# A change to a kernel

A Trainium2 kernel in raw Bass. Each change is traced through the code before it is run; then its result is given, and at the end why.

## The inputs

From the reference program:

~~~python
D_MODEL = 1024
BATCH = 1
SEQ = 512
DEPTH = 2
N_META = 16
N_A_LAYERS = DEPTH // 2
N_B_LAYERS = DEPTH - N_A_LAYERS
NORM_EPS = 1e-6
GDN_QK_HEADS = 8
GDN_V_HEADS = 16
GDN_DK = 128
GDN_DV = 128
GDN_CONV = 4
GDN_CHUNK = 64
GDN_QK_W = GDN_QK_HEADS * GDN_DK
GDN_V_W = GDN_V_HEADS * GDN_DV
GDN_CONV_W = 2 * GDN_QK_W + GDN_V_W
GDN_IN_W = GDN_CONV_W + GDN_V_W + 2 * GDN_V_HEADS
MLA_HEADS = 16
MLA_NOPE = 128
MLA_ROPE = 64
MLA_V = 128
MLA_Q_RANK = 256
MLA_KV_RANK = 128
MLA_QK = MLA_NOPE + MLA_ROPE
MLA_V_W = MLA_HEADS * MLA_V
MLA_IN_W = MLA_Q_RANK + MLA_V_W
ROPE_THETA = 10000.0
Q_BLOCK = 128
DEPTH_2 = 1
CTX_LEN = 256
GRID_W = 64
EPS = 1e-6
MIX_WIDTH = D_MODEL
GLA_WIDTH = MIX_WIDTH // 2
DIFF_WIDTH = MIX_WIDTH - GLA_WIDTH
GLA_HEADS = 4
GLA_DV = GLA_WIDTH // GLA_HEADS
GLA_DK = GLA_DV // 2
GLA_QK = GLA_HEADS * GLA_DK
GLA_GATE_RANK = 16
GLA_GATE_NORM = 16.0
GLA_CHUNK = 64
DIFF_HEADS = 4
DIFF_DV = DIFF_WIDTH // DIFF_HEADS
DIFF_DH = DIFF_DV // 2
def setup_inputs(seed=0):
    out = dict(first_inputs(seed))
    for name, value in second_inputs(seed + 1).items():
        if name != "x":
            out[name + "_2"] = value
    return out
def setup_inputs(seed=0):
    import zlib
    import numpy as np
    out = dict(_drawn_inputs(seed))
    spreads = {}
    factors = {'post_norm': 2.68,
     'gdn_out_norm': 2.867,
     'kv_norm': 4.585,
     'kv_latent_norm': 3.91,
     'mla_q_latent_norm': 8.0,
     'ctx_2': 2.813,
     'b_mod_2': 7.285,
     'norm1_g_2': 8.0,
     'gla_gate_up_2': 3.482,
     'gla_gate_bias_2': 8.0,
     'gla_norm_g_2': 8.0,
     'diff_q_norm_g_2': 8.0,
     'diff_k_norm_g_2': 8.0,
     'diff_lambda_q_2': 64.0,
     'diff_lambda_k_2': 8.0,
     'diff_norm_g_2': 64.0,
     'norm2_g_2': 8.0}
    for name, (base, spread) in spreads.items():
        noise = np.random.default_rng([zlib.crc32(name.encode()), seed]).standard_normal(out[name].shape)
        drawn = base * np.exp(spread * noise) if base else spread * noise
        out[name] = __import__('jax').numpy.asarray(drawn.astype(out[name].dtype))
    for name, factor in factors.items():
        out[name] = (out[name] * factor).astype(out[name].dtype)
    return out
~~~

## The kernel

This version passes the check below. Parts that the changes do not touch are left out, as marked.

~~~python
from contextlib import ExitStack
import concourse.bass as bass
import numpy as np
from concourse import mybir
F32 = mybir.dt.float32
ALU = mybir.AluOpType
ACT = mybir.ActivationFunctionType
AX = mybir.AxisListType
P = 128
D = 1024
KD = D // P
SEQ = 512
# ... lines 13 to 19 left out
QK_HEADS, V_HEADS = 8, 16
# ... lines 21 to 24 left out
MATS = 2 * NCH
# ... lines 26 to 117 left out
REUSED = {
# ... lines 119 to 121 left out
    "xm_d": ("silu", 32), "te": ("r_d", 8), "dnln": ("dt_d", 8),
# ... lines 123 to 125 left out
 "gde": ("invP", 48), "kdd_d": ("invT", 104), "snap_d": ("conv", 32),
# ... lines 127 to 130 left out
    "gsil": ("h_out", 16), "gfin": ("hn0", 8), "fs_d": ("mx", 64), "sqa_d": ("msq", 8), "gsum": ("vec_tr", 1), "fp_d": ("pn", 64), "fv_d": ("pt", 64), "ft_d": ("tr", 64),
# ... lines 132 to 145 left out
def two_blocks(nc, t):
    ctx = ExitStack()
    with ctx:
# ... lines 149 to 153 left out
        res = sb("res", KD * L)
# ... lines 155 to 208 left out
        pre = [scr[:, k * (L + 3):(k + 1) * (L + 3)] for k in range(2)]
# ... lines 210 to 215 left out
        R = [scr[:, a + k * 2 * L:a + (k + 1) * 2 * L] for k in range(8)]
# ... lines 217 to 222 left out
        Ub = [R[5][0:C], res[0:C, 2 * L:4 * L]]
# ... lines 224 to 226 left out
        T64 = res[0:64, 4 * L:4 * L + MATS * 64]
# ... lines 228 to 230 left out
        knat = scr[0:C, a + 18 * L:a + 18 * L + NCH * P]
        a += 18 * L + NCH * P
        oraw = scr[:, a:a + 2 * L]
        r2 = scr[:, a + 2 * L:a + 4 * L]
        assert a + 4 * L <= SCR_N
        vnat = big[0:C, V_HEADS * L:V_HEADS * L + 12 * P]
        modrow = big[:, V_HEADS * L + 12 * P + 512:V_HEADS * L + 12 * P + 512 + 6 * P]
        Sst = [hn_all[:, KD * L + 512 + k * 256:KD * L + 768 + k * 256] for k in range(2)]
        tbuf = hn_all[0:C, KD * L + 1024:KD * L + 1280]
        vkb = hn_all[0:C, KD * L + 1280:KD * L + 1536]
        hcb = [hn_all[0:C, KD * L + x:KD * L + x + 60].rearrange("p (k c h) -> p k c h", k=5, h=2) for x in (1536, 1620)]
        gl = hn_all[:, KD * L + 1600:KD * L + 1612]
        vnb = [big[0:C, V_HEADS * L + 1536 + k * 256:V_HEADS * L + 1792 + k * 256] for k in range(2)]
        def mat(ap, m):
            return ap[:, m * C:(m + 1) * C]
        ROWS = [slice(0, B32), slice(B32, 2 * B32), slice(2 * B32, C)]
        def blk(ap, m, r, q):
            return ap[r, m * C + q.start:m * C + q.stop]
        def blks(ap, r, q):
            return ap.rearrange("p (m n) -> p m n", m=MATS)[r, :, q]
        HAB = "ab"
        OUT_MEANS = ("ms0a", "ms0b", "ms1a", "ms1b")
        SCAN_SIDE = ("v1a", "v1b", "z0a", "z0b", "z1a", "z1b")
        EARLY = 12
        EARLY_ROWS = ("w0a", "w0b", "w1a", "w1b")
        LAST_SIDE = ("z1a", "z1b", "w1a", "w1b")
        def beside(i, l, part):
            nxt = i + 1 < QK_HEADS
            def q(name, a, b):
                if nxt:
                    return [(name, i + 1, a, b)]
                row = {"qa": ("w0a", 0), "qb": ("w0a", 6), "ka": ("w0b", 0), "kb": ("w0b", 6)}[name]
                return [(row[0], i, row[1] + 3 * a // 4, row[1] + 3 * b // 4)]
            v0 = lambda h, a, b: [("v0" + h, i + 1, a, b)] if nxt else [("z0" + h, i, a, b)]
            g = lambda name: [(name, i + 1, 0, 1)] if nxt else []
            own = lambda name: [(name, i, 0, 1)]
            out = lambda name: [(name, i - 1, 0, 1)] if i > 0 else []
            return {(1, 0): q("qa", 0, 4) + own("v0na"), (1, 1): q("qa", 4, 8) + own("m0") + own("v0nb"),
                    (2, 0): q("qb", 0, 4) + out("ms0a") + own("v1na"), (2, 1): q("qb", 4, 8) + out("ms0b") + own("v1nb"),
                    (3, 0): q("ka", 0, 4) + g("g0a") + own("m1") + out("ms1a"), (3, 1): q("ka", 4, 8) + g("g0b") + out("ms1b"),
                    (4, 0): q("kb", 0, 4) + g("g1a") + own("kna"), (4, 1): q("kb", 4, 8) + g("g1b") + own("knb"),
                    (5, 0): v0("a", 0, 4), (5, 1): v0("a", 4, 8), (6, 0): own("m2") + v0("b", 0, 4),
                    (6, 1): v0("b", 4, 8) + own("mt")}[l, part]
        def scan_side(i):
            if i + 1 == QK_HEADS:
# ... lines 276 to 282 stand in the diff
                for part_ in range(2):
                    SIDE += [(x, n_) for x, n_, _, b_ in beside(i_, l_, part_)
                             if b_ == (KD if x in DENSE else EARLY if x in EARLY_ROWS else 1)]
            SIDE += scan_side(i_)
        SIDE += [(x, QK_HEADS - 1) for x in OUT_MEANS]
        SIDES = len(SIDE)
        assert SIDES == GDN_SIDES
        NUMBER = {x: k + 1 for k, x in enumerate(SIDE)}
# ... lines 291 to 297 stand in the diff
                BANK[x_] = 5
            elif x_[0] == "mt":
                BANK[x_], small_ = 3, 1
            else:
                BANK[x_] = 3 + small_ % 3
                small_ += 1
        def side_no(name, n):
            return NUMBER[name, n]
        def side_bank(name, n):
            return BANK[name, n]
        def before(name, n):
            k = side_no(name, n) - 2
            while k >= 0 and BANK[SIDE[k]] != BANK[name, n]:
                k -= 1
            return SIDE[k] if k >= 0 else None
        def gate_no(name, n):
            return 5 * n + 2 * int(name[1]) + HAB.index(name[2]) + 1
        names = """const_in vec_in x_in vec_tr vec_ev x_tr x_ev c_act sq0_done ms0 rstd0 hn0 ba_mm ba_ev gate_gc
            s0 s1 s2 wm_in side_mm side_ev conv silu sq_d r_d gincl_d dperm dsc dtr dnsq
            dmin_d dt_d qk_d kk oss dnr lam_e nprep attn_d gscan invA invB invP invT ks_d t_d w_d vn_d vk_d ds_d
            st_d o_d oe_d sqo_d sso r2_d og_d act_chain dve_chain act_g dve_g go0 go1 go2 go3 gout
            gout_ev go_sq go_acc go_ms go_rstd gres mres act_chain2 dve_chain2 msq mms mrstd mhn md_in md_mm
            krt krf krr lat latsq lms lrs latn mh0 mh1 pj pev ex sc mx pn pt tr pv ogm zs act_chain3 dve_chain3
            cx_in ii0 ii1 ii2 ii3 small_in tab2_in dat doe osr glog_e gln gdx knat2_d gds gexp_in gexp gqk
            gpair gmask gattn mix_d wo_in0 wo_in1 wo_mm x1_d sq3_d ms3 rs3_d mt3_d xm2_d fi0 fi1 fi_mm hid_d
            sg_d fo0 fo1 fo_mm xo_d xo_tr ob_d out_st go_t csil_z rev rr km_d h_out h_in""".split()
        s = {n: sem(n) for n in names}
        s.update({n: s[old] for n, (old, _) in REUSED.items()})
        def up(name, n):
            return s[name], n + REUSED.get(name, (None, 0))[1] + (name in CREDITED)
        def credit(eng, names):
            for name in names:
                eng.sem_inc(s[name], 1)
        spill = nc.dram_tensor("h_spill", (P, KD * L), F32, kind="Internal").ap()
        w_gdn = t["gdn_w_in"][0].rearrange("(k p) n -> p k n", p=P)
        w_mod = t["w_mod_2"][0].rearrange("(k p) n -> p k n", p=P)
        def wslot(k, n, kt=KD):
            return slot[k][:, 0:kt * n].rearrange("p (k n) -> p k n", k=kt)
        act_link = dve_link = None
        block = ctx.enter_context(nc.Block())
        def gemm_out_load(sp, m):
            wv = t["gdn_w_out"][0].rearrange("(k p) n -> p k n", p=P)
            sp.dma_start(wslot(m % 4, P, 16), wv[:, :, m * P:(m + 1) * P]).then_inc(s["go%d" % (m % 4)], 16)
        def gemm_out_pe(pe, src, banks, early, late):
# ... lines 342 to 415 left out
                nc.vector.tensor_tensor(h[:, m, :], h[:, m, :], gtmp[:, m, 0:width], ALU.add).then_inc(s[n + "res"], 1)
# ... lines 417 to 465 left out
        PIECES = [(0, "z"), (0, "ka"), (0, "kb"), (0, "v0"), (0, "v1"), (0, "vm"), (0, "qn"), (0, "qr")]
        for h_ in range(1, MLA_HEADS):
            PIECES += [(h_, "z"), (h_, "qn"), (h_, "qr"), (h_, "ka"), (h_, "kb")]
# ... lines 469 to 474 left out
        def piece_bank(n):
# ... lines 476 to 478 left out
            return {"z": 7, "qn": 6, "qr": 7, "ka": 6, "kb": 7, "v0": 6, "v1": 7, "vm": 6}[kind]
# ... lines 480 to 522 left out
        def mla_pe(pe):
# ... lines 524 to 551 left out
            def piece(h, kind, part=None):
# ... lines 553 to 558 left out
                if last and part != 1:
                    if kind == "qn" and h >= 2:
                        pe.wait_ge(*up("ogm", h - 1))
                    elif PIECES[last - 1][1] == "qr":
# ... lines 563 to 572 left out
                elif kind in ("qn", "qr"):
# ... lines 574 to 576 left out
                elif kind in ("ka", "kb"):
                    x = slice(0, KEYS[1]) if kind == "ka" else slice(KEYS[1], L)
                    ins = mm(PS[:, b_, 0:x.stop - x.start], wkv_pair(p)[:, j, 0:P], ckv[:, x], start=True, stop=True)
                elif kind == "vm":
# ... lines 581 to 596 left out
            for kind in ("ka", "kb", "v0", "v1", "vm"):
# ... lines 598 to 602 left out
            def score(n, q):
# ... lines 604 to 606 left out
                elif n > 0:
# ... lines 608 to 638 left out
            for n in range(MLA_HEADS):
# ... lines 640 to 661 left out
                if nxt:
                    piece(n + 1, "qr")
                    piece(n + 1, "ka")
# ... lines 665 to 669 left out
                if nxt:
                    piece(n + 1, "kb")
# ... lines 672 to 708 left out
        def mla_act(act):
# ... lines 710 to 734 left out
            def piece(h, kind):
# ... lines 736 to 742 left out
                elif kind == "qn":
                    ins = A(qn_b[j], PS[:, b_, :], ACT.Copy)
                elif kind in ("ka", "kb"):
                    x = slice(0, KEYS[1]) if kind == "ka" else slice(KEYS[1], L)
                    ins = A(kn_b[j][:, x], PS[:, b_, 0:x.stop - x.start], ACT.Copy)
                elif kind == "vm":
# ... lines 749 to 770 left out
            for kind in ("z", "ka", "kb", "v0", "v1", "vm", "qn"):
                piece(0, kind)
            for n in range(MLA_HEADS):
# ... lines 774 to 785 left out
                if nxt:
                    piece(n + 1, "ka")
                turned(n, 0)
                if nxt:
                    piece(n + 1, "kb")
# ... lines 791 to 986 left out
        halves_ = [("tile", 31 + k_ // 2, 4 * (k_ % 2), 4 * (k_ % 2) + 4) for k_ in range(20)]
# ... lines 988 to 1007 left out
        for x_ in ORDER:
            if x_[0] == "tile" and x_[3] == KD:
                begun_ += 1
            if x_[0] == "merge_a":
                MERGE_BANK.append(2 + (begun_ + 1) % 2)
                MERGE_TE.append(begun_)
                MERGE_NEXT[begun_ + 1] = x_[1] + 1
# ... lines 1015 to 1017 left out
        for x_ in ORDER:
            PAIR_USES += {"lam": lambda x: [("lam", 0, "lam_d", 1)], "glog": lambda x: [("glog", x[1], "glog_e", x[1] + 1)],
# ... lines 1020 to 1025 left out
                      "perm": lambda x: [("perm", x[1], "drope", 2 * x[1] + 2)]}.get(x_[0], lambda x: [])(x_)
        masked_, copied_ = 1, 0
        for k_, x_ in enumerate(PAIR_USES):
            if x_[0] == "lv":
                if LV[x_[1]][1] < 5:
                    masked_ += 1
                    PAIR_USES[k_] = x_ + ("gmask", masked_)
                else:
                    copied_ += 1
                    PAIR_USES[k_] = x_ + ("gcopy", copied_)
        PAIR_AT = {x_[0:2]: k_ for k_, x_ in enumerate(PAIR_USES)}
# ... lines 1037 to 1102 left out
        def b2_pe(pe):
# ... lines 1104 to 1108 left out
            def tile(n, ka, kb):
# ... lines 1110 to 1112 left out
                if ka == 0:
# ... lines 1114 to 1120 left out
                for k in range(ka, kb):
# ... lines 1122 to 1126 left out
                    elif kind in ("gq", "gr", "dq"):
# ... lines 1128 to 1135 left out
                if kb == KD:
# ... lines 1137 to 1388 left out
        def b2_act(act):
# ... lines 1390 to 1406 left out
            def tile(n, ka, kb):
                if kb < KD:
# ... lines 1409 to 1416 left out
                elif kind == "gv":
                    ins = A(gv[:, m, idx * 256:(idx + 1) * 256], PS[:, b, 0:256], ACT.Copy)
                elif kind == "gq":
                    ins = A(gq[:, idx, :], PS[:, b, :], ACT.Copy, scale=0.125)
                elif kind == "gr":
# ... lines 1422 to 1424 left out
                elif kind == "dq":
# ... lines 1426 to 1849 left out
        def _(sp):
# ... lines 1851 to 1891 left out
            sp.dma_start(spill, res[:, :]).then_inc(s["h_out"], 16)
            used("kb", 0)
            qk_weights(1)
            used("v1b", 0)
            v_weights(1)
            for i in range(QK_HEADS):
# ... lines 1898 to 1901 left out
                if i + 2 < QK_HEADS:
                    used("kb", i + 1)
                    qk_weights(i + 2)
                if i + 1 < QK_HEADS:
                    used("m2", i)
                    mod_weights(i + 1, 0)
                if i + 2 < QK_HEADS:
                    used("v1b", i + 1)
                    v_weights(i + 2)
                if i + 2 == QK_HEADS:
                    used("kb", i + 1)
                    gemm_out_load(sp, 0)
                    used("v1b", i + 1)
                    gemm_out_load(sp, 1)
                if i + 1 < QK_HEADS:
                    used("z1b", i)
                    z_weights(i + 1)
            used("m2", QK_HEADS - 1)
            gemm_out_load(sp, 3)
            used("z1b", QK_HEADS - 1)
# ... lines 1922 to 1925 left out
            sp.wait_ge(*up("h_out", 16))
# ... lines 1927 to 1931 left out
        def _(pe):
# ... lines 1933 to 1958 left out
            for k in range(KD):
                pe.wait_ge(*up("hn0", k + 1))
# ... lines 1961 to 1971 left out
            def gate_sums():
                pe.wait_ge(*up("ba_ev", 1))
                mm(PS[0:C, 0, 0:96], const("incl", C), GV[:, K_G * 96:K_G * 96 + 96], start=True, stop=True)
                mm(PS[0:C, 1, 0:96], ones[0:C, 0:C], GV[:, K_G * 96:K_G * 96 + 96], start=True, stop=True)\
                    .then_inc(s["gate_gc"], 1)
# ... lines 1977 to 2003 left out
            def natural(name, n):
                b = begin(name, n)
                if name[0] == "v":
                    pe.wait_ge(*up("silu", 4 * n + 3 + int(name[1])))
# ... lines 2008 to 2066 left out
            def item(name, n, ka=0, kb=KD):
                if name in EARLY_ROWS:
                    early_rows(name, n, range(ka, kb))
                elif name[0] == "g":
                    gates(name, n)
                elif name == "mt":
                    mod_columns(name, n)
                elif name[0:2] == "ms":
                    out_mean(name, n)
                elif name[0] == "m":
                    modulate(name, n)
                elif name in DENSE:
                    dense(name, n, range(ka, kb))
                else:
                    natural(name, n)
            def invert(i):
                U = Ub[i % 2]
# ... lines 2084 to 2086 left out
                T64_ = T64.rearrange("p (m n) -> p m n", m=MATS)
                P6_ = P6.rearrange("p (m n) -> p m n", m=MATS)
                for l in range(1, LEVELS):
# ... lines 2090 to 2094 left out
                    for name, n, ka, kb in beside(i, l, 0):
                        item(name, n, ka, kb)
# ... lines 2097 to 2106 left out
                    for name, n, ka, kb in beside(i, l, 1):
                        item(name, n, ka, kb)
# ... lines 2109 to 2113 left out
                for name, n, ka, kb in beside(i, 5, 0):
                    item(name, n, ka, kb)
                pe.wait_ge(*up("side_ev", side_no("knb", i)))
                pe.wait_ge(*up("dmin_d", 5 * min(i + 2, QK_HEADS) - 1))
# ... lines 2118 to 2124 left out
                for name, n, ka, kb in beside(i, 5, 1):
                    item(name, n, ka, kb)
# ... lines 2127 to 2131 left out
                for name, n, ka, kb in beside(i, 6, 0):
                    item(name, n, ka, kb)
# ... lines 2134 to 2137 left out
                for name, n, ka, kb in beside(i, 6, 1):
                    item(name, n, ka, kb)
            def scan(i):
                n = i + 1
                qk_, U = qkb[i % 2], Ub[i % 2]
                todo = [(x, k) for x in scan_side(i) for k in range(EARLY if x[0] in EARLY_ROWS else KD)]
                def fill(j):
                    for (name, of), k in todo[len(todo) * j // 24:len(todo) * (j + 1) // 24]:
                        (early_rows if name in EARLY_ROWS else dense)(name, of, range(k, k + 1))
                pe.wait_ge(*up("invT", i * 13 + 13))
                pe.wait_ge(*up("side_ev", side_no("knb", i)))
                pe.wait_ge(*up("attn_d", i + 1))
                for c in range(NCH):
                    x = slice(c * C, (c + 1) * C)
                    if c > 0:
                        pe.wait_ge(*up("st_d", i * 5 + c))
                        mm(PS[0:C, 0, 0:256], qk_[:, 1, x], Sst[c % 2], start=True, stop=True).then_inc(s["ks_d"], 1)
                    fill(4 * c)
                    if c > 0:
                        pe.wait_ge(*up("t_d", i * 5 + c))
                    for h in range(2):
                        rhs = tbuf[:, h * P:(h + 1) * P] if c > 0 else vnat[:, h * 6 * P:h * 6 * P + P]
                        ins = mm(PS[0:C, 0, 256 + h * P:256 + (h + 1) * P], mat(U, 6 * h + c), rhs, start=True,
                                 stop=True)
                    ins.then_inc(s["w_d"], 1)
                    fill(4 * c + 1)
                    if n < QK_HEADS:
                        if c == 0:
                            squares(0, n)
                    if c < NCH - 1:
                        pe.wait_ge(*up("vk_d", i * 5 + c + 1))
                        mm(PS[:, 1, 0:256], knat[:, c * P:(c + 1) * P], vkb, start=True, stop=True)\
                            .then_inc(s["ds_d"], 1)
                    fill(4 * c + 2)
                    pe.wait_ge(*up("vn_d", i * 6 + c + 1))
                    if c == 1:
                        pe.wait_ge(*up("side_ev", side_no("mt", i)))
                    if c >= 2:
                        pe.wait_ge(*up("oe_d", i * 6 + c - 1))
                    for h in range(2):
                        o = PS[:, 2 + c % 2, h * C:(h + 1) * C]
                        if c > 0:
                            mm(o, Sst[c % 2][:, h * P:(h + 1) * P], egb[:, h, x], start=True, stop=False)
                        ins = mm(o, vnb[c % 2][:, h * P:(h + 1) * P], mat(AT, 6 * h + c), start=(c == 0), stop=True)
                    ins.then_inc(s["o_d"], 1)
                    fill(4 * c + 3)
                    if n < QK_HEADS:
                        if c == 0:
# ... lines 2186 to 2203 stand in the diff
                scan(i)
            for name in OUT_MEANS:
                item(name, QK_HEADS - 1)
            pe.wait_ge(*up("oe_d", 6 * QK_HEADS))
            gemm_out_pe(pe, og, HALVES, up("og_d", QK_HEADS - 1), up("og_d", QK_HEADS))
            mla_pe(pe)
            b2_pe(pe)
        @block.scalar
        def _(act):
            nonlocal act_link
            chain = Chain(act, s["act_chain"])
            act_link = chain.link
            credit(act, ["ob_d"])
            A = nc.scalar.activation
            act.wait_ge(*up("x_tr", 1))
            A(hT[:, :, 0:N_META], PS[:, 1, 0:KD * N_META].rearrange("p (k n) -> p k n", k=KD), ACT.Copy)\
                .then_inc(s["x_ev"], 1)
            for n in range(4):
                b = 2 + 2 * (n % 2)
                act.wait_ge(*up("x_tr", n + 2))
                A(hT[:, :, N_META + n * P:N_META + (n + 1) * P],
                  PS[:, b:b + 2, :].rearrange("p b (k n) -> p (b k) n", n=P), ACT.Copy).then_inc(s["x_ev"], 1)
            act.wait_ge(*up("x_ev", 5))
            for k in range(KD):
                A(sq0[:, k, :], hT[:, k, :], ACT.Square).then_inc(s["sq0_done"], 1)
            act.wait_ge(*up("vec_tr", 1))
            A(vecs[:, 0:2 * P + 4], PS[:, 0, 0:2 * P + 4], ACT.Copy).then_inc(s["vec_ev"], 1)
            act.wait_ge(*up("ms0", 1))
            act_link(A(two(rstd0), halves(6), ACT.Ln, bias=eps))
            A(rstd0, rstd0, ACT.Exp, scale=-0.5).then_inc(s["rstd0"], 1)
            ba = PS[0:C, 0, 0:192].rearrange("p (c n) -> p c n", n=32)
            gx = [ga[:, 96 * k:96 * k + 96] for k in range(8)]
            g3 = [x.rearrange("p (c h) -> p c h", h=V_HEADS) for x in gx]
            act.wait_ge(*up("vec_in", 16 * 24))
            A(nega, alog, ACT.Exp).then_inc(s["act_g"], 1)
            act.wait_ge(*up("vec_ev", 1))
            for n, name in enumerate(("c", "cctx")):
                act.wait_ge(*up("csil_z", 1))
                A(csil[:, n::32], cols(name), ACT.Silu).then_inc(s["c_act"], 1)
            act.wait_ge(*up("ba_mm", 1))
            A(two(bap), PS[:, 4:6, 0:HALF], ACT.Copy).then_inc(s["act_g"], 1)
            def gates_a():
                act.wait_ge(*up("ba_mm", 2))
                A(g3[0], ba[:, :, 0:16], ACT.Exp, scale=-1.0).then_inc(s["act_g"], 1)
            def gates_b():
                act.wait_ge(*up("dve_g", 1))
                act_link(A(gx[3], gx[2], ACT.Exp))
                A(gx[3], gx[3], ACT.Ln, bias=one[0:C]).then_inc(s["act_g"], 1)
            def gates_c():
                act.wait_ge(*up("gate_gc", 1))
                A(GV[:, 0:96], PS[0:C, 0, 0:96], ACT.Copy).then_inc(s["act_g"], 1)
                A(gx[4], PS[0:C, 0, 0:96], ACT.Exp).then_inc(s["act_g"], 1)
                act.wait_ge(*up("dve_g", 2))
                A(gx[5], gx[5], ACT.Exp).then_inc(s["act_g"], 1)
# ... lines 2258 to 2262 left out
            def raw(name, n):
                c = ("q", "k", "v0", "v1").index(name[:-1])
                b = half(name)
                src = ready(name, n)
                if n > 0 or c >= 2:
                    act.wait_ge(*up("conv", n * 4 + c - 1))
                    act.wait_ge(*up("silu", n * 4 + c - 1))
                tile = (n, n + 8, n * 2 + 16, n * 2 + 17)[c]
                A(acc[c % 2][:, b * HALF:(b + 1) * HALF], src, ACT.Copy, scale=CONV[:, 3, tile:tile + 1])
                A(pre[c % 2][:, 3 + b * HALF:3 + (b + 1) * HALF], src, ACT.Copy).then_inc(s["side_ev"], 1)
            def silu(c, n):
                act.wait_ge(*up("conv", n * 4 + c + 1))
                A(act6[:, c, :], acc[c % 2], ACT.Silu).then_inc(s["silu"], 1)
            def square(n):
                act.wait_ge(*up("silu", n * 4 + 2))
# ... lines 2278 to 2286 left out
            def decay(name, n):
                src = ready(name, n)
                if n > 0:
                    act.wait_ge(*up("attn_d", n))
                b = half(name)
                A(egbn[:, int(name[1]), b * HALF:(b + 1) * HALF], src, ACT.Exp).then_inc(s["side_ev"], 1)
            def pair_decay(n):
                act.wait_ge(*up("dmin_d", n * 5 + 5))
                A(DT, DT, ACT.Exp).then_inc(s["dt_d"], 1)
            def norm_log(w, n):
                act.wait_ge(*up("rr", 2 * n + w + 1))
                A(two(lrn[:, w * L:(w + 1) * L]), halves(4), ACT.Ln, bias=(eps128, eps)[w], scale=(float(P), 1.0)[w])\
                    .then_inc(s["rev"], 1)
# ... lines 2300 to 2302 left out
            def early_part(name, n):
                src = ready(name, n)
                act.wait_ge(*up("conv", 4 * QK_HEADS))
                act.wait_ge(*up("silu", 4 * QK_HEADS))
# ... lines 2307 to 2335 left out
            def invert(i):
                n = i + 1
                nxt = n < QK_HEADS
# ... lines 2339 to 2343 left out
                if nxt:
                    raw("qa", n)
# ... lines 2346 to 2349 left out
                if nxt:
                    raw("qb", n)
# ... lines 2352 to 2355 left out
                if nxt:
                    decay("g0a", n)
                mod_row("m1", i)
                means("ms1a")
                if nxt:
                    raw("ka", n)
                    decay("g0b", n)
# ... lines 2363 to 2365 left out
                if nxt:
                    decay("g1a", n)
                natural("kna", i)
                if nxt:
                    raw("kb", n)
                    decay("g1b", n)
                else:
                    early_part("w0b", i)
                natural("knb", i)
                if nxt:
                    pair_decay(n)
                    silu(0, n)
                    silu(1, n)
                    square(n)
                    raw("v0a", n)
                else:
                    zgate("z0a", i)
                mod_row("m2", i)
                if nxt:
                    raw("v0b", n)
                else:
                    zgate("z0b", i)
                mod_cols(i)
            def scan(i):
                n = i + 1
                if n < QK_HEADS:
                    norm_log(0, n)
                    if i == 0:
                        act.wait_ge(*up("h_out", 16))
                    output(0, i)
                    norm_log(1, n)
                    norm_exp(n)
                    raw("v1a", n)
                    output(1, i)
                    raw("v1b", n)
                    output(2, i)
                    silu(2, n)
                    zgate("z0a", i)
                    output(3, i)
                    zgate("z0b", i)
                    output(4, i)
                    silu(3, n)
                    zgate("z1a", i)
                    output(5, i)
                    zgate("z1b", i)
                else:
                    for c in range(NCH):
                        output(c, i)
                        if c in (1, 2):
                            zgate({1: "z1a", 2: "z1b"}[c], i)
# ... lines 2416 to 2444 stand in the diff
                scan(i)
            for name in OUT_MEANS:
                out_log(name, QK_HEADS - 1)
            out_rstd(QK_HEADS - 1)
            gemm_out_act(act, "g", yT, two, halves)
            mla_act(act)
            b2_act(act)
        @block.vector
        def _(dve):
            nonlocal dve_link
            chain = Chain(dve, s["dve_chain"])
            dve_link = chain.link
            credit(dve, ["og_d", "hid_d", "xo_d"])
            V = nc.vector
            V.memset(csil[:, :], 0.0).then_inc(s["csil_z"], 1)
            dve.wait_ge(*up("const_in", 16))
            dve.wait_ge(*up("vec_ev", 1))
            dve.wait_ge(*up("rstd0", 1))
# ... lines 2463 to 2468 stand in the diff
            dve.wait_ge(*up("act_g", 3))
            dve_link(V.tensor_tensor(g3[1], ba[:, :, 16:32], dtb.rearrange("p (o h) -> p o h", o=1)
                                     .broadcast_to([C, NCH, 16]), ALU.add))
            dve_link(V.tensor_scalar(gx[2], gx[1], -1.0, None, ALU.mult))
            V.tensor_tensor(gx[2], gx[2], gx[1], ALU.min).then_inc(s["dve_g"], 1)
            dve.wait_ge(*up("act_g", 4))
            dve_link(V.tensor_scalar(gx[0], gx[0], 1.0, None, ALU.add))
            dve_link(V.reciprocal(GV[:, K_BETA * 96:K_BETA * 96 + 96], gx[0]))
            dve_link(V.scalar_tensor_tensor(out=gx[1], in0=gx[1], scalar=0.0, in1=gx[3], op0=ALU.max, op1=ALU.add))
            dve_link(V.tensor_scalar(gx[1], gx[1], -1.0, None, ALU.mult))
            V.tensor_tensor(GVk[:, K_G], g3[1], nega.rearrange("p (o h) -> p o h", o=1).broadcast_to([C, NCH, 16]),
                            ALU.mult).then_inc(s["ba_ev"], 1)
            dve.wait_ge(*up("act_g", 6))
            V.tensor_scalar(GV[:, K_EGN * 96:K_EGN * 96 + 96], gx[4], -1.0, None, ALU.mult)
            V.tensor_tensor(gx[5], PS[0:C, 1, 0:96], GV[:, 0:96], ALU.subtract).then_inc(s["dve_g"], 1)
# ... lines 2484 to 2492 stand in the diff
                for j in steps:
                    ins = V.scalar_tensor_tensor(out=acc[c % 2], in0=pre[c % 2][:, j:j + L], scalar=CONV[:, j, tile:tile + 1],
                                                 in1=acc[c % 2], op0=ALU.mult, op1=ALU.add)
                    if j < 2:
                        dve_link(ins)
                    else:
                        ins.then_inc(s["conv"], 1)
            def b3(ap, n=2):
                return ap.rearrange("p (b c n) -> p b c n", b=n, n=C)
            h2 = lambda ap: ap.rearrange("p (h n) -> p h n", h=2)
            rep = lambda ap: ap.rearrange("p (o n) -> p o n", o=1).broadcast_to([C, 2, L])
            def chunk_gates(n):
                hc = hcb[n % 2]
                dve_link(V.tensor_copy(hc[:, :, :, :], GVk[:, :, :, 2 * n:2 * n + 2]))
                V.tensor_tensor(gincl.rearrange("p (h c n) -> p h c n", h=2, n=C),
                                const("incl", C).rearrange("p (a b n) -> p a b n", a=1, b=1).broadcast_to([C, 2, NCH, C]),
                                hc[:, K_G].rearrange("p c (h o) -> p h c o", o=1).broadcast_to([C, 2, NCH, C]),
                                ALU.mult).then_inc(s["gincl_d"], 1)
            def exponent(name, n):
                h, b = int(name[1]), HAB.index(name[2])
                dve.wait_ge(*up("side_ev", side_no(name, n)))
                at = h * L + b * HALF
                V.tensor_tensor(DT[:, at:at + HALF].rearrange("p (c n) -> p c n", n=C),
                                PS[0:C, side_bank(name, n), 0:HALF].rearrange("p (c n) -> p c n", n=C),
                                hcb[n % 2][:, K_GC, HC * b:HC * b + HC, h:h + 1].broadcast_to([C, HC, C]), ALU.subtract)\
                    .then_inc(s["dmin_d"], 1)
            def bounded(n):
                dve.wait_ge(*up("dmin_d", n * 5 + 4))
                V.tensor_scalar(DT, DT, 0.0, None, ALU.min).then_inc(s["dmin_d"], 1)
            def normalise(n):
                dve.wait_ge(*up("r_d", n + 1))
                V.tensor_tensor(qkb[n % 2], act6[:, 0:2, :], h2(lrn), ALU.mult).then_inc(s["qk_d"], 1)
            def pair_mask(w, n):
                dve.wait_ge(*up("kk", 2 * n + w + 1))
                V.tensor_tensor(b3((kkm, kqm)[w]), PS[0:C, 4:6, 0:HALF].rearrange("p b (c n) -> p b c n", n=C),
                                const(("strict", "incl")[w], C).rearrange("p (a b n) -> p a b n", a=1, b=1)
                                .broadcast_to([C, 2, HC, C]), ALU.mult).then_inc(s["km_d"], 1)
            def pair_matrix(n):
                dve.wait_ge(*up("dt_d", n + 1))
                dve.wait_ge(*up("km_d", 2 * n + 1))
                dve_link(V.tensor_tensor(h2(NT), h2(DT), rep(kkm), ALU.mult))
                n4 = NT.rearrange("p (h c n) -> p h c n", h=2, n=C)
                V.tensor_tensor(n4, n4, hcb[n % 2][:, K_BETA].rearrange("p c (h o) -> p h c o", o=1)
                                .broadcast_to([C, 2, NCH, C]), ALU.mult).then_inc(s["nprep"], 1)
            ident32 = const("ident32", C).rearrange("p (o n) -> p o n", o=1).broadcast_to([C, MATS, B32])
            c12 = lambda ap: ap.rearrange("p (m n) -> p m n", n=B32)
            def start_inverse(n):
# ... lines 2540 to 2545 left out
                dve_link(ins)
                dve_link(V.tensor_tensor(c12(TUc[:, 1]), ident32, c12(TUc[:, 1]), ALU.subtract))
# ... lines 2548 to 2554 left out
            def output_decays(n, h):
                if h == 0:
                    dve_link(V.tensor_copy(gl, egbn.rearrange("p h (c n) -> p (h c) n", n=C)[:, :, C - 1]))
# ... lines 2558 to 2561 left out
            def out_scale(n):
                dve.wait_ge(*up("r2_d", n + 1))
                dve_link(V.scalar_tensor_tensor(out=oraw, in0=oraw, scalar=col("gdnout"), in1=r2, op0=ALU.mult,
# ... lines 2565 to 2568 left out
            def invert(i):
                n = i + 1
                nxt = n < QK_HEADS
                U = Ub[i % 2]
                for l in range(1, LEVELS):
# ... lines 2574 to 2576 left out
                    if l == 2 and nxt:
                        dve.wait_ge(*up("attn_d", i + 1))
                        chunk_gates(n)
                    if l == 3 and nxt:
                        exponent("g0a", n)
                        convolve(0, n, (0,))
                    if l == 4 and nxt:
                        convolve(0, n, (2,))
                        exponent("g1a", n)
# ... lines 2586 to 2591 left out
                    if l == 3 and nxt:
                        exponent("g0b", n)
                        convolve(0, n, (1,))
                a, b, c = ROWS
                def diagonal(w, r):
                    k = r.stop - r.start
                    o = T64.rearrange("p (m n) -> p m n", m=MATS)[r, :, r] if w == 0 else blks(U, r, r)
# ... lines 2599 to 2604 left out
                if nxt:
                    exponent("g1b", n)
                dve.wait_ge(*up("invB", i * 6 + 5))
                V.tensor_copy(T64.rearrange("p (m n) -> p m n", m=MATS)[b, :, a], c12(PS[b, 3, 0:MATS * B32]))\
                    .then_inc(s["invT"], 1)
                V.tensor_copy(blks(U, a, b), c12(PS[a, 4, 0:MATS * B32])).then_inc(s["invT"], 1)
                if nxt:
                    bounded(n)
                    convolve(1, n)
# ... lines 2614 to 2620 left out
                V.tensor_copy(blks(U, slice(0, 64), c), PS[0:64, 2, 0:MATS * 24].rearrange("p (m n) -> p m n", m=MATS))\
                    .then_inc(s["invT"], 1)
            def scan(i):
                n = i + 1
                nxt = n < QK_HEADS
                hc = hcb[i % 2]
                for c in range(NCH):
                    if c > 0:
                        dve.wait_ge(*up("ks_d", i * 5 + c))
                        for h in range(2):
                            ins = V.scalar_tensor_tensor(out=tbuf[:, h * P:(h + 1) * P], in0=PS[0:C, 0, h * P:(h + 1) * P],
                                                         scalar=hc[:, K_EGN, c, h:h + 1],
                                                         in1=vnat[:, (6 * h + c) * P:(6 * h + c + 1) * P],
                                                         op0=ALU.mult, op1=ALU.add)
                        ins.then_inc(s["t_d"], 1)
                    dve.wait_ge(*up("w_d", i * 6 + c + 1))
                    for o, kind, done in ((vkb, K_KD, "vk_d"), (vnb[c % 2], K_BETA, "vn_d")):
                        if kind == K_KD and c == NCH - 1:
                            continue
                        V.tensor_tensor(h2(o), h2(PS[0:C, 0, 256:512]),
                                        hc[:, kind, c, :].rearrange("p (h o) -> p h o", o=1).broadcast_to([C, 2, P]),
                                        ALU.mult).then_inc(s[done], 1)
                    if c < NCH - 1:
                        dve.wait_ge(*up("ds_d", i * 5 + c + 1))
                        if c == 0:
                            ins = V.tensor_copy(Sst[1], PS[:, 1, 0:256])
                        else:
                            dve.wait_ge(*up("st_d", i * 5 + c))
                            for h in range(2):
                                x = slice(h * P, (h + 1) * P)
                                ins = V.scalar_tensor_tensor(out=Sst[(c + 1) % 2][:, x], in0=Sst[c % 2][:, x],
                                                             scalar=gl[:, 6 * h + c:6 * h + c + 1], in1=PS[:, 1, x],
                                                             op0=ALU.mult, op1=ALU.add)
                        ins.then_inc(s["st_d"], 1)
                    if nxt:
                        if c == 1:
                            normalise(n)
                        if c == 2:
                            convolve(2, n)
                        if c == 3:
                            pair_mask(0, n)
                            convolve(3, n)
                        if c == 4:
                            pair_mask(1, n)
# ... lines 2665 to 2689 stand in the diff
            out_scale(QK_HEADS - 1)
            out_gate(QK_HEADS - 1)
            gemm_out_dve(dve, "g", "post0", yT, hT, L)
            mla_dve(dve)
            b2_dve(dve)
INPUTS = ["x", "meta_tokens", "pre_norm", "post_norm", "gdn_w_in", "gdn_conv_w", "gdn_a_log", "gdn_dt_bias",
          "gdn_out_norm", "gdn_w_out", "kv_norm", "kv_w_down", "kv_latent_norm", "kv_w_up", "mla_w_in",
          "mla_q_latent_norm", "mla_w_q_up", "mla_w_out", "c_2", "ctx_2", "c_ctx_2", "w_mod_2", "b_mod_2",
          "norm1_g_2", "w_in_2", "gla_gate_up_2", "gla_gate_bias_2", "gla_norm_g_2", "diff_q_norm_g_2",
          "diff_k_norm_g_2", "diff_lambda_q_2", "diff_lambda_k_2", "diff_norm_g_2", "w_out_2", "norm2_g_2",
          "w_ffn_in_2", "w_ffn_out_2"]
def kernel(**inputs):
    import numpy as _np
    import concourse.bacc as _bacc
    from concourse.bass_utils import run_bass_kernel_spmd as _run
    nc = _bacc.Bacc("TRN2", target_bir_lowering=False, num_devices=1)
    arrays = {name: _np.ascontiguousarray(inputs[name]) for name in INPUTS}
    arrays["tables"] = _tables()
    arrays["tables2"] = _tables2()
    t = {name: nc.dram_tensor("in_" + name, a.shape, F32, kind="ExternalInput").ap() for name, a in arrays.items()}
    t["out"] = nc.dram_tensor("out_0", (1, SEQ, D), F32, kind="ExternalOutput").ap()
    two_blocks(nc, t)
    r = _run(nc, [{"in_" + name: a for name, a in arrays.items()}], core_ids=[0])
    return r.results[0]["out_0"]
~~~

## The check

Each version is built for the chip and then run in the instruction-level simulator with its race detector on. The run must end, and the outputs must be finite and agree with the reference within bounds. A version can fail by a data race, a semaphore race, a deadlock, NaN or inf, wrong values, a read of memory that it has not written, or a refusal by the build. The simulator fills memory that was never written with NaN and refuses most reads of bytes that still belong to an earlier tile. The race detector takes semaphore waits and drains, with what follows from them, as order. Queue order serves between TensorE's matmuls and transposes, except in the row-tile case below; on another engine it does not order a compute instruction's write after an earlier compute instruction's read, whatever the distance. It also counts as data races, when nothing orders them, two engines on one PSUM bank and 32-partition quadrant, reads included; two matmuls from different row tiles of one tiling mode into one bank and quadrant; and two Pool instructions in which different Q7 cores both read or both write the same 16 partitions, the cores being counted from each operand's start partition. A wait on an engine's compute instruction covers its earlier compute instructions. Most reads of SBUF or PSUM bytes last written under another tensor's name are refused, padding included.

## Change 1, to the kernel above

~~~diff
--- before.py
+++ after.py
@@ -276,7 +276,7 @@
                 return [(x, i) for x in LAST_SIDE]
             return [(x, i if x[0] == "z" else i + 1) for x in SCAN_SIDE]
         DENSE = tuple(x + y for x in ("q", "k", "v0", "v1", "z0", "z1") for y in HAB)
-        SIDE = [(x, 0) for x in ("qa", "qb", "ka", "kb", "v0a", "g0a", "g0b", "v0b", "g1a", "g1b", "v1a", "v1b")]
+        SIDE = [(x, 0) for x in ("qa", "qb", "ka", "g0a", "g0b", "g1a", "g1b", "kb", "v0a", "v0b", "v1a", "v1b")]
         SMALL0 = len(SIDE)
         for i_ in range(QK_HEADS):
             for l_ in range(1, 7):
@@ -291,7 +291,9 @@
         BANK = {}
         dense_, small_ = 0, 0
         for k_, x_ in enumerate(SIDE):
-            if k_ < SMALL0 or x_[0] in DENSE + EARLY_ROWS or x_[0] in OUT_MEANS and x_[1] == QK_HEADS - 1:
+            if k_ < SMALL0 and x_[0][0] == "g":
+                BANK[x_] = {"g0a": 2, "g0b": 3, "g1a": 0, "g1b": 1}[x_[0]]
+            elif k_ < SMALL0 or x_[0] in DENSE + EARLY_ROWS or x_[0] in OUT_MEANS and x_[1] == QK_HEADS - 1:
                 BANK[x_] = 6 + dense_ % 2
                 dense_ += 1
             elif x_[0] == "m2":
@@ -2186,18 +2188,22 @@
                             squares(1, n)
                         if c in (2, 3):
                             products(c - 2, n)
-            item("qa", 0)
+            item("qa", 0, 0, 2)
             gate_rows()
-            for name in ("qb", "ka"):
+            item("qa", 0, 2, KD)
+            item("qb", 0, 0, 6)
+            gate_sums()
+            item("qb", 0, 6, KD)
+            for name in ("ka", "g0a", "g0b", "g1a", "g1b", "kb", "v0a"):
                 item(name, 0)
-            gate_sums()
-            for name in ("kb", "v0a", "g0a", "g0b", "v0b", "g1a", "g1b"):
-                item(name, 0)
+            item("v0b", 0, 0, 4)
             squares(0, 0)
+            item("v0b", 0, 4, KD)
             squares(1, 0)
             item("v1a", 0)
-            item("v1b", 0)
+            item("v1b", 0, 0, 2)
             products(0, 0)
+            item("v1b", 0, 2, KD)
             products(1, 0)
             for i in range(QK_HEADS):
                 invert(i)
@@ -2416,29 +2422,27 @@
                         if c >= 4:
                             early_part({4: "w1a", 5: "w1b"}[c], i)
             act.wait_ge(*up("x_ev", 5))
+            gates_a()
+            gates_b()
             raw("qa", 0)
-            gates_a()
+            gates_c()
             raw("qb", 0)
-            gates_b()
             raw("ka", 0)
+            for name in ("g0a", "g0b", "g1a", "g1b"):
+                decay(name, 0)
+            pair_decay(0)
             raw("kb", 0)
-            gates_c()
             silu(0, 0)
-            raw("v0a", 0)
-            decay("g0a", 0)
-            decay("g0b", 0)
             silu(1, 0)
             square(0)
+            raw("v0a", 0)
+            norm_log(0, 0)
             raw("v0b", 0)
-            decay("g1a", 0)
-            decay("g1b", 0)
-            norm_log(0, 0)
             norm_log(1, 0)
             norm_exp(0)
             raw("v1a", 0)
+            silu(2, 0)
             raw("v1b", 0)
-            pair_decay(0)
-            silu(2, 0)
             silu(3, 0)
             for i in range(QK_HEADS):
                 invert(i)
@@ -2463,6 +2467,13 @@
             for k in range(KD):
                 V.scalar_tensor_tensor(out=hn[:, k, :], in0=hT[:, k, :], scalar=col("pre0", k), in1=rstd0,
                                        op0=ALU.mult, op1=ALU.mult).then_inc(s["hn0"], 1)
+            dve.wait_ge(*up("h_out", 16))
+            dve.wait_ge(*up("hn0", KD))
+            V.memset(T64, 0.0)
+            V.memset(Ub[1], 0.0)
+            for k in range(2):
+                ins = V.memset(pre[k][:, 0:3], 0.0)
+            dve_link(ins)
             ba = PS[0:C, 0, 0:192].rearrange("p (c n) -> p c n", n=32)
             gx = [ga[:, 96 * k:96 * k + 96] for k in range(8)]
             g3 = [x.rearrange("p (c h) -> p c h", h=V_HEADS) for x in gx]
@@ -2484,9 +2495,6 @@
             dve.wait_ge(*up("act_g", 7))
             dve_link(V.tensor_tensor(GV[:, K_KD * 96:K_KD * 96 + 96], gx[5], GV[:, K_BETA * 96:K_BETA * 96 + 96],
                                      ALU.mult))
-            for k in range(2):
-                ins = V.memset(pre[k][:, 0:3], 0.0)
-            dve_link(ins)
             def convolve(c, n, steps=range(3)):
                 tile = (n, n + 8, n * 2 + 16, n * 2 + 17)[c]
                 dve.wait_ge(*up("side_ev", side_no(("qb", "kb", "v0b", "v1b")[c], n)))
@@ -2665,25 +2673,22 @@
                             pair_matrix(n)
                 if nxt:
                     start_inverse(n)
+            chunk_gates(0)
+            convolve(0, 0)
+            for name in ("g0a", "g0b", "g1a", "g1b"):
+                exponent(name, 0)
+            bounded(0)
+            convolve(1, 0)
             V.memset(Ub[0], 0.0)
             V.memset(Tw, 0.0)
             V.memset(Uw, 0.0)
-            chunk_gates(0)
-            convolve(0, 0)
-            convolve(1, 0)
-            for name in ("g0a", "g0b", "g1a", "g1b"):
-                exponent(name, 0)
-            bounded(0)
+            convolve(2, 0)
             normalise(0)
-            convolve(2, 0)
             pair_mask(0, 0)
-            pair_mask(1, 0)
             pair_matrix(0)
             start_inverse(0)
+            pair_mask(1, 0)
             convolve(3, 0)
-            dve.wait_ge(*up("h_out", 16))
-            V.memset(T64, 0.0)
-            V.memset(Ub[1], 0.0)
             for i in range(QK_HEADS):
                 invert(i)
                 scan(i)
~~~

### Trace

1. Hunks in order.
- `SIDE` puts the four gate items of head 0 after `ka`.
- `BANK` gives them 2, 3, 0, 1 instead of the 6/7 rotation.
- The PE prologue splits dense items around `gate_rows`, `gate_sums`, `squares` and `products`.
- The ACT prologue moves `gates_a/b/c` and `pair_decay` earlier and `silu(2,0)` before `raw("v1b",0)`.
- DVE does the `h_out` wait and the memsets of `T64`, `Ub[1]` and `pre` right after `hn0`, adding a wait on `hn0` KD.
- The old `pre` memset goes away.
- The DVE prologue is reordered: the gates come first, and `pair_mask(1,0)` comes after `start_inverse(0)`.

2. Do the three orders agree with the numbering? SIDE is qa1 qb2 ka3 g0a4 g0b5 g1a6 g1b7 kb8 v0a9 v0b10 v1a11 v1b12. PE issues qa, qb, ka, the four gates, kb, v0a, v0b, v1a, v1b. ACT evacuates in the same order, so `side_mm` and `side_ev` counts match. The list length stays 12, so `assert SIDES == GDN_SIDES` is unaffected.

3. Does the rotation shift? The old `dense_` was 12 after the prologue and is now 8, both even. `("qa",1)` therefore stays on bank 6. The prologue banks are qa6 qb7 ka6 kb7 v0a6 v0b7 v1a6 v1b7. `before("kb",0)` scans back past the gates to qb, on bank 7. `before("v0a",0)` is ka. `small_` is untouched by the new branch, so the first `v0na` is on bank 3, the next small item `m0` on 4, and `v0nb` on 5.

4. Gates in banks 0 and 1: can g1a or g1b overwrite `gate_sums` results still being read? ACT reads bank 0 in `gates_c`, and DVE reads bank 1 in `V.tensor_tensor(gx[5], PS[0:C, 1, 0:96], ...)`. `chunk_gates(0)` is issued on DVE after `dve.wait_ge(*up("act_g", 7))` and increments `gincl_d`. The gate matmuls consume `gincl`. The body of `gates` is left out, but a wait on `gincl_d` covers both reads: act_g 7 is ACT's last gate increment, and the bank 1 read is earlier on DVE. Bank 0's `ba` was released before `gate_sums`: that waits `ba_ev` 1, which follows act_g 3 and 4 and the DVE read of `ba`.

5. Banks 2 and 3 earlier held x transposes. ACT's `x_ev` copies precede `sq0`, `ms0`, `rstd0` and `hn0`, and PE waits for `hn0` before its projections. Those reads are ordered.

6. After the gates, who next writes banks 0 to 3? Each bank is read by ACT `decay` and then DVE `exponent`, which waits `side_ev` for that item. `bounded(0)` waits `dmin_d` 4, and `start_inverse(0)` follows on DVE. A PE wait on the prepared inverse thus covers banks 0, 1 and 2. For bank 3, `before("v0na",0)` is now g0b rather than None. `gate_no("g0b",0)` is 2, and the DVE gate order still makes that count right.

7. Does ACT deadlock in the gates?
- `gates_a` waits `ba_mm` 2, which PE supplies after two k-steps of qa.
- `gates_b` waits `dve_g` 1. DVE needs act_g 3, just given, and `h_out`.
- `raw("qa",0)` needs only the finished qa.
- `gates_c` waits `gate_gc`. PE issues it inside qb after `ba_ev`, whose DVE side needs act_g 4, already given.
- Next comes dve_g 2, which DVE gives after act_g 6.

qb uses bank 7 and does not wait for ACT's `raw("qa")`. No cycle is present.

8. Does the early `h_out` wait close a cycle through SP? The spill DMA stands before `used("kb", 0)`, the first printed use-wait. The SP lines before it are left out. The DMA reads `res`, which ACT has filled before `rstd0`, and nothing printed ties it to later DVE work. No cycle shows.

9. Do the early memsets destroy live bytes? `T64` and `Ub[1]` lie in `res`. The spill's read ends with `h_out` 16. DVE's own hT reads end with the added `dve.wait_ge(*up("hn0", KD))`. ACT's `sq0` reads precede `rstd0`, already waited. PE readers of `T64` come much later. `pre[k][:, 0:3]` needs zeros before `convolve(0,0)`, and `dve_link(ins)` waits on the last memset, covering all four. ACT writes columns from 3 up, so there is no overlap.

10. Middle of the prologue. `decay` four times, then `pair_decay(0)`, which waits `dmin_d` 5. DVE: `chunk_gates`, `convolve(0,0)` (side_ev 2, already given), four exponents, `bounded`. None needs a later ACT instruction. Then `raw("kb",0)` frees `convolve(1,0)` at side_ev 8, and `silu(0,0)` and `silu(1,0)` need conv 1 and 2. `raw("v0a")` waits conv 1 and silu 1, so `acc[0]` is free.

11. Norms. PE runs `squares(0,0)` after four steps of v0b, and `sq_d` comes from `square(0)`, before `raw("v0a",0)`. `norm_log(0,0)` wants `rr` 1. PE then finishes v0b, ACT takes `raw("v0b")`, and `squares(1,0)` gives `rr` 2. `raw("v1a")` waits conv 2 and silu 2. `silu(2,0)` waits conv 3, from `convolve(2,0)`, placed before `normalise(0)` and needing side_ev 10. It completes.

12. End. PE v1b needs side_ev 10, and after two steps `products(0,0)` needs `qk_d` 1 from `normalise`, which needs `r_d` 1. DVE `pair_mask(0,0)` gives km_d 1, and `pair_matrix` waits exactly `km_d` 1 and `dt_d` 1. PE completes v1b and `products(1,0)`, DVE does `pair_mask(1,0)`, and `convolve(3,0)` needs side_ev 12, given by `raw("v1b")` after `silu(2,0)`. No cycle.

13. The moved `pair_mask(1,0)` reads banks 4 and 5. Can PE write them first? The wait for `start_inverse` no longer covers that read. The first side item on those banks is `m0` in `beside(0,1,1)`, bank 4. Part 0 has only qa on 6 and v0na on 3. Between the parts lie the hidden level lines, where the second product takes the first one's evacuated result. The copies printed in `invert` are DVE's, later than `pair_mask(1,0)`, so such a wait would cover the read. The exact line is left out. `start_inverse` shows `ident32` and `TUc`, with no printed use of `kqm`.

14. `Ub[0]`, `Tw` and `Uw` are zeroed after the exponents. Their zeros had to survive `chunk_gates` and `convolve` before, so they do not share bytes with what those write, and they still precede `start_inverse(0)`. They are plain memsets on whole buffers.

15. Weighing: counts, banks and waits all line up. The riskiest new access is PE's bank 4 write in level 1 against the late `pair_mask(1,0)` read, resting on the DVE evacuation wait between the halves. Next is g1a and g1b over banks 0 and 1, closed by `dve.wait_ge(*up("act_g", 7))` ahead of `gincl_d`. The forecast is a pass, with the leftover risk a PSUM race.

Verdict before the run: it passes the check (chance of passing: 77 in 100).

### Result

The version passed the check. It also gave the right result on a Trainium2 chip.

## Why change 1 passed

A near version failed with a data race:

~~~text
RaceCondition: Single-core race (core 0)
WRITE(res) without proper synchronization with prior op READ(res) which is DVE instruction #6, but this WRITE is only synchronized with DVE instructions through #0.
Prior Instruction I-13140 : DVE TensorScalarPtr out=[dt.float32@hn_all_set+2112:[[6144, 128], [1, 528]]] in=[dt.float32@res_set+2112:[[4224, 128], [1, 528]], dt.float32@vecs_set+132:[[384, 128], [1, 1]], dt.float32@scr_set+12288:[[19880, 128], [1, 528]]] op0=AluOpType.mult reverse0=False op1=AluOpType.mult reverse1=False apply_transpose=False is_tensor_scalar_addr=False is_scalar_tensor_tensor=True is_tensor_tensor_scan=False negate_second_output=False  update:S[hn0]++1
[cut]
~~~

From that version to this one:

~~~diff
--- before.py
+++ after.py
@@ -2469,4 +2469,5 @@
                                        op0=ALU.mult, op1=ALU.mult).then_inc(s["hn0"], 1)
             dve.wait_ge(*up("h_out", 16))
+            dve.wait_ge(*up("hn0", KD))
             V.memset(T64, 0.0)
             V.memset(Ub[1], 0.0)
~~~

The easiest break is the early clearing of `res`. `hT` and the scratch share that tensor: `T64` starts at 4·528 = 2112, and `Ub[1]` covers 1056 to 2112. The loop that builds `hn` reads `hT` just before, so `V.memset(T64, 0.0)` overwrites operands of recent DVE instructions. `dve.wait_ge(*up("h_out", 16))` covers only the spill DMA. The added `dve.wait_ge(*up("hn0", KD))` covers all eight reads.

The near version lacks only that line. Its message names a read of `res_set+2112` that increments `hn0`: the k = 4 trip, DVE #6 after the `csil` memset (#1) and trips 0 to 3. The write is synchronized only through #0. The message does not print it; it is likely the `T64` memset, since `Ub[1]` ends where this read begins. The deciding rule is the checker's: queue order on DVE does not order a write after an earlier read.

In the older place the clearing followed linked and semaphore-waited DVE work, which covered those reads. The gate banks hold because the DVE reaches `chunk_gates(0)` only after `act_g` 7 and its own read of bank 1.

The trace in hindsight. The forecast was right. Step 9 decided it: it named the added `hn0` wait as the end of the DVE's own `hT` reads, which is the fault of the near version. The counts hold on recount: twelve `SIDE` entries, eight rotating items, `gate_no("g0b",0)` 2, `act_g` 7. Steps 4, 6, 7 and 13 leaned on bodies left out (`gates`, the `invert` waits, `gate_rows`). The checker's pass settles for this program the doubt about `pair_mask(1,0)` against bank 4, and those about banks 0 and 1 and the SP order. The separate chip run shows a right result only; it does not prove each order. The trace named `pair_mask(1,0)` as the riskiest access, while the near run shows the memsets over `res`.

To carry over. When a DVE memset of scratch that aliases a live tensor is moved up behind the instructions that read it, check for a semaphore wait or an explicit drain that covers the last of those reads; a wait on the DMA that also read the tensor does not by itself cover them.
